# A change to a kernel

A Trainium2 kernel in raw Bass. Each change is traced through the code before it is run; then its result is given, and at the end why.

## The inputs

From the reference program:

~~~python
D_MODEL = 1024
BATCH = 1
SEQ = 256
DEPTH = 2
CHUNK = 64
D_HEAD = 64
QBLOCK = 128
ROPE_THETA = 10000.0
EPS = 1e-6
A_HEADS = 4
A_DV = 2 * D_HEAD
B_HEADS = 8
B_LOOKBACK = 8
B_BAND = (B_LOOKBACK + 1) * CHUNK
B_MAX_REL = 256
B_REL_SIZE = CHUNK + B_MAX_REL
C_HEADS = 4
C_DV = 2 * D_HEAD
N_BRANCH = 3
D_FF = 2816
A_QK = A_HEADS * 2 * D_HEAD
A_V = A_HEADS * A_DV
B_QKV = B_HEADS * D_HEAD
C_QK = C_HEADS * D_HEAD
C_V = C_HEADS * C_DV
SPLITS = (A_QK, A_QK, A_V, B_QKV, B_QKV, B_QKV, C_QK, C_QK, C_V, C_V, N_BRANCH * D_MODEL)
IN_COLS = sum(SPLITS)
DEPTH_2 = 1
GRID_W = 64
CTX_LEN = 256
D_MIX = D_MODEL
F_WIDTH = D_MIX // 4
N_FGROUPS = 4
FGROUP_DIM = F_WIDTH // N_FGROUPS
SSD_WIDTH = D_MIX - F_WIDTH
SSD_HEAD_DIM = 64
SSD_HEADS = SSD_WIDTH // SSD_HEAD_DIM
SSD_GROUPS = 4
HEADS_PER_GROUP = SSD_HEADS // SSD_GROUPS
D_STATE = 128
BC_WIDTH = SSD_GROUPS * D_STATE
CONV_DIM = SSD_WIDTH + 2 * BC_WIDTH
D_CONV = 7
CHUNK_2 = 128
XBC_OFF = F_WIDTH + SSD_WIDTH
def setup_inputs(seed=0):
    out = dict(first_inputs(seed))
    for name, value in second_inputs(seed + 1).items():
        if name != "x":
            out[name + "_2"] = value
    return out
def setup_inputs(seed=0):
    import zlib
    import numpy as np
    out = dict(_drawn_inputs(seed))
    spreads = {}
    factors = {'ffn1_norm': 3.332,
     'a_q_norm': 4.504,
     'a_k_norm': 4.52,
     'a_lambda_q1': 4.159,
     'a_subln': 4.328,
     'b_q_norm': 8.0,
     'b_k_norm': 8.0,
     'c_out_norm': 16.975,
     'ffn2_norm': 4.953,
     'b_ada_2': 13.679,
     'g_post_mix_2': 23.712,
     'g_post_ffn_2': 23.832,
     'conv_b_2': 46.529,
     'd_skip_2': 46.222,
     'g_ssd_2': 23.336,
     'a_lambda_q2': 3.685,
     'b_rel_bias': 3.731,
     'ctx_2': 8.0,
     'c_ctx_2': 7.156,
     'g_pre_mix_2': 7.481,
     'g_pre_ffn_2': 6.224,
     'a_log_2': 3.793}
    for name, (base, spread) in spreads.items():
        noise = np.random.default_rng([zlib.crc32(name.encode()), seed]).standard_normal(out[name].shape)
        drawn = base * np.exp(spread * noise) if base else spread * noise
        out[name] = __import__('jax').numpy.asarray(drawn.astype(out[name].dtype))
    for name, factor in factors.items():
        out[name] = (out[name] * factor).astype(out[name].dtype)
    return out
~~~

## The kernel

This version passes the check below. Parts that the changes do not touch are left out, as marked.

~~~python
import math
from contextlib import ExitStack
import numpy as np
import concourse.bass as bass
from concourse import mybir
F32 = mybir.dt.float32
F32R = mybir.dt.float32r
ALU = mybir.AluOpType
ACT = mybir.ActivationFunctionType
AX = mybir.AxisListType
P = 128
D = 1024
KT = D // P
S = 256
ST = S // P
DEPTH = 2
# ... lines 17 to 22 left out
SLAB = BLK * P
FFN_SLABS = 3 * FI
NGRP = 9
PROJ0 = FFN_SLABS
GATE0 = PROJ0 + 2 * NGRP
NGATE = 12
BR0 = GATE0 + NGATE
WOUT0 = BR0 + 6
FFN20 = WOUT0 + 4
LAYER_SLABS = FFN20 + FFN_SLABS
WIN20 = 0
WIN2_SLABS = 12
WOUT20 = WIN20 + WIN2_SLABS
FFN30 = WOUT20 + 4
BLOCK2_SLABS = FFN30 + FFN_SLABS
N_SLABS = DEPTH * LAYER_SLABS + BLOCK2_SLABS
NS = 5
# ... lines 40 to 47 stand in the diff
    for g in range(N_SLABS):
        order.append((False, g))
        l, pos = divmod(g, LAYER_SLABS)
# ... lines 51 to 57 stand in the diff
    return order
STREAM = weight_stream()
PLACE = {g: i for i, (is_ada, g) in enumerate(STREAM) if not is_ada}
ADA_PLACE = {a: i for i, (is_ada, a) in enumerate(STREAM) if is_ada}
SPLITS = {g: sum(1 for h in range(g + 1) if PLACE[h] % NS == PLACE[g] % NS) for g in PLACE}
def at_least(eng, sem, n):
    if n > 0:
        eng.wait_ge(sem, n)
# ... lines 66 to 69 left out
        self.eng, self.sem, self.n = eng, sem, 0
    def done(self, ins):
        self.n += 1
        ins.then_inc(self.sem, 1)
        self.eng.wait_ge(self.sem, self.n)
# ... lines 75 to 99 left out
RB = 258
def build_program(nc, t):
    ctx = ExitStack()
    base = [1280]
    def at(name, shape, dtype, offset):
        return nc.alloc_sbuf_tensor_at(name, shape, dtype, offset=offset)
    def sb(name, shape, dtype=F32):
        size = 4 * int(np.prod(shape[1:]))
        base[0] += (size + 31) // 32 * 32
        return at(name, shape, dtype, base[0] - (size + 31) // 32 * 32)
# ... lines 110 to 113 left out
    assert ring0 % 256 == 0
    raw = sb("raw", [P, NS, SLAB])
    wlo = at("wlo", [P, NS, SLAB], F32R, ring0)
    whi = sb("whi", [P, NS, SLAB], F32R)
    xT = sb("xT", [P, KT, S])
    gains_all = sb("gains_all", [P, 3 * DEPTH * KT])
    hhi0 = operand_base()
    hhi = sb("hhi", [P, KT, S], F32R)
    hlo = sb("hlo", [P, KT, S], F32R)
    ident = sb("ident", [P, P])
# ... lines 124 to 129 stand in the diff
    t_gate = at("t_gate", [P, 512], F32, f0)
# ... lines 131 to 139 left out
    rscale = sb("rscale", [P, RB])
    g0 = operand_base()
    gate_sig = sb("gate_sig", [P, 3 * KT, S])
    relbias = at("relbias", [P, BH, S], F32, g0 + 4 * 2 * KT * S)
    a0 = base[0]
    qkA = sb("qkA", [P, ST, 2, 512])
# ... lines 146 to 148 left out
    b0 = base[0]
    qkB = sb("qkB", [P, ST, 2, 512])
    y_b = at("y_b", [P, ST, 512], F32, b0)
    c0 = base[0]
    qkC = sb("qkC", [P, ST, 2, 256])
    t0 = base[0]
    tmp = sb("tmp", [P, 2, 1024])
    score0 = at("score0", [P, 8, P], F32, t0 + 4096)
    sq = at("sq", [P, KT, S], F32, t0)
    for first in (hhi0, g0, a0, c0, t0, base[0]):
        assert first % 256 == 192, first
    hid_hi, hid_lo = ([at(f"hid_{part}{b}", [P, 2, S], F32R, at_b + 2048 * j) for b, at_b in enumerate((c0, base[0]))]
                      for j, part in enumerate(("hi", "lo")))
    qkT = sb("qkT", [P, 8, S])
    sqB = at("sqB", [P, 2, 1024], F32, base[0])
    pT = sb("pT", [P, 16, P])
# ... lines 165 to 168 left out
    assert v0 % 256 == 192
    h1hi = sb("h1hi", [P, KT, S], F32R)
    h1lo = sb("h1lo", [P, KT, S], F32R)
    vA, vB, vC, gC = (at(name, [P, ST, 512], F32, hhi0 + 4096 * j) for j, name in enumerate(("vA", "vB", "vC", "gC")))
    m_hi = at("m_hi", [P, KT, S], F32R, hhi0)
    m_lo = at("m_lo", [P, KT, S], F32R, hhi0 + 8192)
    pv = sb("pv", [P, PVN])
    rope_cos = sb("rope_cos", [P, ST, HD])
    rope_sin = sb("rope_sin", [P, ST, HD])
    cosg = sb("cosg", [P, ST, 2, HD])
    sing = sb("sing", [P, ST, 2, HD])
    decay = sb("decay", [P, CH, S])
    small = sb("small", [P, 256])
    assert base[0] <= 229344, base[0]
    spare = [g0]
    def over(name, shape, dtype=F32):
        size = 4 * int(np.prod(shape[1:]))
        spare[0] += size
        return at(name, shape, dtype, spare[0] - size)
# ... lines 188 to 192 left out
    spare[0] = (spare[0] + 31) // 32 * 32
    seg = over("seg", [P, 2, 2, 3, P])
    assert spare[0] <= a0
    yw = at("yw", [P, XC, S], F32, spare[0] - 6144)
# ... lines 197 to 202 left out
    spare[0] = a0
# ... lines 204 to 212 left out
    d0 = spare[0]
# ... lines 214 to 219 left out
    hs0 = spare[0]
    gated = at("gated", [P, KT, S], F32, d0)
    hstate = over("hstate", [P, 2, 2, 768])
    zex = at("zex", [P, XC, S], F32, hs0 + 6144)
    small2 = over("small2", [P, 1000])
    assert spare[0] <= 229344, spare[0]
# ... lines 226 to 231 stand in the diff
        return small2[:, sm_at[0] - n:sm_at[0]]
# ... lines 233 to 239 left out
    ps = ctx.enter_context(nc.psum_tensor("ps", [P, 8, 512], F32))
    ps_flat = ps[:, :, :].rearrange("p b n -> p (b n)")
    def sem(name):
        return ctx.enter_context(nc.semaphore(name))
# ... lines 244 to 247 left out
    const_landed = sem("const_landed")
# ... lines 249 to 260 left out
        sem(n) for n in ("gate_scaled", "gate_evac", "sig_ready", "hid_ready", "hid_hi_ready", "hid_lo_ready"))
# ... lines 262 to 265 left out
    att_free = sem("att_free")
# ... lines 267 to 277 left out
    act_step = sem("act_step")
# ... lines 279 to 285 stand in the diff
    dtT_ready, dt_tok_done = sem("dtT_ready"), sem("dt_tok_done")
# ... lines 287 to 291 left out
    sums_done, tail_exp_ready = sem("sums_done"), sem("tail_exp_ready")
# ... lines 293 to 299 left out
    NATT = 17
    TA, SA1, SA0, TB, WA, PVA, SB1, SB0, TC, WB1, PVB1, WB0, PVB0, SC, PVC, TYAB, TYC = range(NATT)
    def slab_used(eng, g):
# ... lines 303 to 308 stand in the diff
        else:
            slab_used(eng, BLOCK2_0 + WIN20 + c // 2)
# ... lines 311 to 314 left out
    def _(sp):
# ... lines 316 to 319 left out
        def load(g):
            while loaded[0] <= PLACE[g]:
# ... lines 322 to 325 left out
                sp.dma_start(raw[:, slot, :], t["w"][i]).then_inc(landed[slot], 16)
                loaded[0] += 1
        for l in range(DEPTH):
            first = l * LAYER_SLABS
            for pos in range(LAYER_SLABS):
                if pos == PROJ0 - 6:
                    at_least(sp, y_ready, 3 * l)
                    sp.dma_start(pv[:, :], t["pv"][l]).then_inc(pv_landed, 16)
                if pos == PROJ0 + 2:
                    at_least(sp, br_evac, 6 * l)
                    sp.dma_start(relbias[:, :, :], t["relbias"][l]).then_inc(bias_landed, 16)
                if l == DEPTH - 1 and pos == FFN20 + 8:
                    sp.wait_ge(m_ready, 2 * DEPTH)
                    for dst, src in ((ctxT, "ctx"), (dft_tok, "dft_tok"), (dft_chan, "dft_chan"), (tri, "tri"), (pc, "pc")):
                        sp.dma_start(dst.ap(), t[src]).then_inc(tables_landed, 16)
                load(first + pos)
        for pos in range(BLOCK2_SLABS):
            load(BLOCK2_0 + pos)
# ... lines 344 to 348 left out
    def _(pool):
        step = Steps(pool, pool_step)
        def cut_lo(g):
            slot = PLACE[g] % NS
            pool.wait_ge(hi_done[slot], SPLITS[g])
            pool.tensor_tensor(wlo[:, slot, :], raw[:, slot, :], whi[:, slot, :].bitcast(F32),
                               ALU.subtract).then_inc(lo_done[slot], 1)
        for n in range(NF3):
            for j in range(1, 4):
                pool.wait_ge(sq_ready, 4 * n + j + 1)
                ins = pool.tensor_tensor(sq[:, 0:2, :], sq[:, 0:2, :], sq[:, 2 * j:2 * j + 2, :], ALU.add)
# ... lines 360 to 366 left out
        for pos in range(WIN20 + 2, WOUT20):
            cut_lo(BLOCK2_0 + pos)
            for c in (2 * (pos - WIN20 - 3), 2 * (pos - WIN20 - 3) + 1):
# ... lines 370 to 376 left out
        for pos in range(WOUT20, FFN30 + 2):
            cut_lo(BLOCK2_0 + pos)
    @block.scalar
    def _(act):
        step = Steps(act, act_step)
        def cut_hi(g):
            if g >= N_SLABS:
                return
            slot = PLACE[g] % NS
            act.wait_ge(landed[slot], 16 * (PLACE[g] // NS + 1))
            act.activation(whi[:, slot, :], raw[:, slot, :], ACT.Copy).then_inc(hi_done[slot], 1)
# ... lines 388 to 397 left out
        def sigmoid(v):
# ... lines 399 to 404 stand in the diff
            act.activation(rsq0[:, 0:width], rsq0[:, 0:width], ACT.Exp, scale=-0.5).then_inc(rsq_ready, 1)
        def ffn(g0, f):
# ... lines 407 to 409 left out
            def hidden_hi(i):
# ... lines 411 to 413 left out
                act.activation(hid_hi[i % 2][:, :, :], t_hid[:, :], ACT.Copy).then_inc(hid_hi_ready, 1)
# ... lines 415 to 426 left out
        act.dma_start(cvec[:, :], t["cvec"]).then_inc(cvec_landed, 16)
        act.dma_start(ones[:, :], t["ones"]).then_inc(ones_landed, 16)
        for dst, src in ((ident, "ident"), (rope_cos, "rope_cos"),
                         (rope_sin, "rope_sin"), (decay, "decay")):
            act.dma_start(dst.ap(), t[src]).then_inc(const_landed, 16)
# ... lines 432 to 436 left out
        for l in range(DEPTH):
# ... lines 438 to 445 left out
            if l == 0:
                act.wait_ge(c_low, 1)
                sigmoid(csilu[:, :]).then_inc(c_sig, 1)
# ... lines 449 to 461 left out
            def group(g):
# ... lines 463 to 475 left out
            def evacuate(stage, dst, banks):
                act.wait_ge(att_full, l * NATT + stage + 1)
                act.activation(dst, ps_flat[:, 2048:2048 + banks], ACT.Copy).then_inc(att_free, 1)
# ... lines 479 to 517 left out
            group(7)
# ... lines 519 to 521 left out
            group(8)
# ... lines 523 to 555 left out
            act.wait_ge(att_full, l * NATT + TYAB + 1)
            act.activation(yT_hi[:, 0:8, :], ps_flat[:, 2048:4096], ACT.Copy).then_inc(yT_hi_ready, 1)
# ... lines 558 to 561 left out
            gate_exp(11)
            cut_hi(m + 34)
# ... lines 564 to 569 stand in the diff
                act.wait_ge(m_ready, 2 * l + half + 1)
                act.activation(m_hi[:, 4 * half:4 * half + 4, :], merged[:, 4 * half:4 * half + 4, :],
                               ACT.Copy).then_inc(m_hi_ready, 1)
# ... lines 573 to 575 left out
            split_piece(n + 2, 0)
            split_piece(n + 2, 1)
# ... lines 578 to 583 stand in the diff
            ffn(m, 2 * l + 1)
        act.wait_ge(tables_landed, 16 * 5)
# ... lines 586 to 590 left out
        b2 = BLOCK2_0
# ... lines 592 to 594 left out
        cut_hi(b2 + WIN20 + 2)
        rsqrt2(0, 512)
        for k in range(KT):
            act.wait_ge(h32_ready, k + 2)
            act.activation(hx_hi[:, k, :], h32[:, k, :], ACT.Copy).then_inc(hx_hi_ready, 1)
# ... lines 600 to 603 left out
        for p in range(WIN2_SLABS):
            for c in (2 * p, 2 * p + 1):
                if 1 <= c <= NCONV:
                    conv_exps(c - 1)
# ... lines 608 to 614 stand in the diff
            if p == 3:
                act.wait_ge(dt_u, 1)
                act.activation(dln, dabs, ACT.Ln).then_inc(dt_ln, 1)
        act.wait_ge(sums_done, 1)
        act.activation(tail_exp, ps[:, 6, 128:224], ACT.Exp).then_inc(tail_exp_ready, 1)
        act.wait_ge(dft1_done, 1)
        act.activation(w1[:, :, :], ps_flat[:, 0:1024], ACT.Copy).then_inc(w1_ready, 1)
        act.wait_ge(z_low, 1)
        sigmoid(zex[:, :, :]).then_inc(z_sig, 1)
        for j in range(10):
            act.wait_ge(tok_done, j + 1)
            dst = xs_tok[:, :, j * P:(j + 1) * P] if j < XC else b_tok[:, :, (j - XC) * P:(j - XC + 1) * P]
            act.activation(dst, ps[:, 4 + j % 2, :].rearrange("p (t n) -> p t n", n=P), ACT.Copy).then_inc(tok_ready, 1)
        act.wait_ge(dft2_done, 1)
        act.activation(ycat[:, 0:2, :], ps[:, 2, :], ACT.Copy).then_inc(dft_ready, 1)
        act.wait_ge(states_done, 2)
        for k in range(8):
            act.wait_ge(bc_done, k + 1)
            if k >= 2:
                act.wait_ge(y_step, k - 1)
# ... lines 635 to 642 stand in the diff
        act.wait_ge(dft_ready, 1)
        act.activation(hhi[:, 0:2, :], ycat[:, 0:2, :], ACT.Copy).then_inc(ycat_hi_ready, 1)
        rsqrt2(1, S)
        for j in range(1, 4):
            act.wait_ge(y_normed, j)
            act.activation(hhi[:, 2 * j:2 * j + 2, :], ycat[:, 2 * j:2 * j + 2, :], ACT.Copy).then_inc(ycat_hi_ready, 1)
        cut_hi(b2 + WOUT20 + 4)
        cut_hi(b2 + WOUT20 + 5)
        for j in range(4):
            slab_used(act, b2 + WOUT20 + j)
            act.activation(sq[:, 2 * j:2 * j + 2, :], ps[:, 4 + j, :], ACT.Square).then_inc(sq2_ready, 1)
        rsqrt2(2, S)
        cut_hi(b2 + FFN30 + 2)
# ... lines 656 to 659 left out
        for j in range(4):
            act.wait_ge(gx_ready, j + 1)
            act.activation(hhi[:, 2 * j:2 * j + 2, :], gx[:, j % 2, :], ACT.Copy).then_inc(h_hi_ready, 1)
        cut_hi(b2 + FFN30 + 3)
        ffn(b2 + FFN30, 2 * DEPTH)
        for j in range(4):
            if j < 3:
                act.wait_ge(acc_done, 3 * 2 * DEPTH + j + 1)
            else:
                slab_used(act, b2 + FFN30 + FFN_SLABS - 1)
# ... lines 670 to 672 left out
    def _(pe):
        def weights(g):
# ... lines 675 to 689 stand in the diff
            pe.matmul(out, w_lo, hi, start=False, stop=False, skip_group_check=skip)
            return pe.matmul(out, w_hi, lo, start=False, stop=stop, skip_group_check=skip)
        def token_sums(n, token_major):
            bank = 6 if token_major else 7
# ... lines 694 to 696 left out
            for k in range(2):
                ins = pe.matmul(ps[:, bank, 0:S], ones[:, :], sq[:, k, :], start=(k == 0), stop=(k == 1))
            if token_major:
                for tt in range(ST):
                    for k in range(2):
                        ins = pe.matmul(ps[:, bank, S + tt:S + tt + 1], sq[:, k, tt * P:(tt + 1) * P],
                                        ones[:, 0:1], start=(k == 0), stop=(k == 1))
            ins.then_inc(ssum_done, 1)
        def ffn(g0, f, n, h_hi, h_lo):
            def chunk(g, bank):
                slot = weights(g)
                for c in range(2):
                    for k in range(KT):
                        ins = block3(ps[:, bank, c * S:(c + 1) * S], slot, c * KT + k, h_hi[:, k, :],
# ... lines 711 to 722 left out
            at_least(pe, gate_evac, f * FI)
            at_least(pe, hid_ready, f * FI)
            for j in range(4):
                pe.wait_ge(h_lo_ready, 4 * n + j + 1)
                for half in range(2):
                    slot = weights(g0 + half) if j == 0 else PLACE[g0 + half] % NS
                    for c in range(2):
                        for k in (2 * j, 2 * j + 1):
                            ins = block3(ps[:, 4 + half, c * S:(c + 1) * S], slot, c * KT + k, h_hi[:, k, :], h_lo[:, k, :],
# ... lines 732 to 737 stand in the diff
                if i >= 2:
                    pe.wait_ge(gate_evac, f * FI + i - 1)
                elif f in (1, 3):
                    pe.wait_ge(mods_evac, f // 2 + 1)
# ... lines 742 to 758 left out
        for l in range(DEPTH):
# ... lines 760 to 762 left out
            def group(g):
                if g >= 2:
                    pe.wait_ge(proj_evac, NGRP * l + g - 1)
                for half in range(2):
                    slot = weights(m + PROJ0 + 2 * g + half)
                    for kk in range(4):
                        k = 4 * half + kk
                        if g == 0 and kk % 2 == 0:
                            pe.wait_ge(h_lo_ready, 4 * (n + 1) + k // 2 + 1)
                        w_hi, w_lo = (w[:, slot, kk * 512:(kk + 1) * 512] for w in (whi, wlo))
# ... lines 773 to 781 left out
            def stage(k):
                at_least(pe, att_free, l * NATT + k)
            def transposes(k, tiles):
                for j, tile in enumerate(tiles):
                    ins = pe.transpose(ps_flat[:, 2048 + j * P:2048 + (j + 1) * P], tile, ident[:, :])
# ... lines 787 to 796 left out
            def gate_slab(k):
                bank = (k + 2) % 4
# ... lines 799 to 821 left out
            if l == 0:
                pe.wait_ge(const_landed, 64)
# ... lines 824 to 896 left out
            stage(TYAB)
            pe.wait_ge(y_ready, 3 * l + 2)
            transposes(TYAB, [y[:, tt, c * P:(c + 1) * P] for y in (y_a, y_b) for c in range(4) for tt in range(ST)])
            gate_slab(10)
# ... lines 901 to 912 stand in the diff
                    stage(NATT)
                if q >= 2:
                    pe.wait_ge(br_evac, 6 * l + q - 1)
                slot = weights(m + BR0 + q)
                for mm in range(4):
                    c = (q % 2) * 1024 + mm * S
                    for k in range(4):
                        kk = 4 * (q // 2) + k
                        ins = block3(ps_flat[:, c:c + S], slot, mm * 4 + k, yT_hi[:, kk, :], yT_lo[:, kk, :],
                                     start=(k == 0), stop=(k == 3))
                ins.then_inc(used[slot], 1)
            def wout(q, half):
                slot = weights(m + WOUT0 + q) if half == 0 else PLACE[m + WOUT0 + q] % NS
                pe.wait_ge(m_lo_ready, 2 * l + half + 1)
                for c in range(2):
                    for k in range(4 * half, 4 * half + 4):
                        ins = block3(ps[:, q, c * S:(c + 1) * S], slot, c * KT + k, m_hi[:, k, :],
# ... lines 930 to 944 stand in the diff
        def sums2(k, count, bank, src, waits):
            for j in range(count):
                if j % (count // len(waits)) == 0:
                    pe.wait_ge(sq2_ready, waits[j // (count // len(waits))])
                ins = pe.matmul(ps[:, bank, 0:src.shape[2]], ones[:, :], src[:, j, :],
                                start=(j == 0), stop=(j == count - 1))
            ins.then_inc(sum2_done, 1)
        pe.wait_ge(tables_landed, 16 * 5)
        pe.wait_ge(hid_ready, 2 * DEPTH * FI)
        sums2(0, KT, 3, sq2[:, :, :], [1])
        def projection(c):
            width = 512 if c <= 10 else S
            slot = weights(BLOCK2_0 + WIN20 + c // 2)
# ... lines 958 to 975 left out
        LE, GE, GT, LT = (tri[:, j, :] for j in range(4))
# ... lines 977 to 983 stand in the diff
                    ins = pe.transpose(ps[:, 5, 24 * j:24 * j + 24], dtT[0:24, j * P:(j + 1) * P], ident[0:24, 0:24])
                ins.then_inc(dt_tok_done, 1)
            if c == 10:
# ... lines 987 to 992 left out
                for q, terms in enumerate(sums):
                    for j, (lhs, rhs) in enumerate(terms):
                        ins = pe.matmul(ps[:, 6, 128 + 12 * q:140 + 12 * q], lhs, rhs, start=(j == 0),
                                        stop=(j == len(terms) - 1))
                ins.then_inc(sums_done, 1)
        pe.wait_ge(uz_evac, 8)
        for tt in range(ST):
            for ch in range(2):
                ins = pe.matmul(ps[:, tt, ch * S:(ch + 1) * S], ycat[:, ch, tt * P:(tt + 1) * P], dft_chan[:, :, :],
                                start=True, stop=True)
        ins.then_inc(dft1_done, 1)
        for j in range(10):
# ... lines 1005 to 1008 left out
            for q in range(4):
                ins = pe.transpose(ps[:, 4 + j % 2, q * P:(q + 1) * P], src[:, q * P:(q + 1) * P], ident[:, :])
# ... lines 1011 to 1017 left out
                                    start=(tt == 0 and part == 0), stop=(tt == 1 and part == 1))
# ... lines 1019 to 1024 stand in the diff
                tok = slice(tt * P, (tt + 1) * P)
                ins = pe.matmul(ps[:, 6 + tt, g * P:(g + 1) * P], b_t[:, g, tok], c_t[:, g, tok], start=True, stop=True)
        ins.then_inc(cb_done, 1)
        def state(d, g, tiles):
            bank, col = tiles[0] + 2 * d + g // 2, (g % 2) * S
            pairs = tiles[1]
            for j, (lhs, rhs) in enumerate(pairs):
                ins = pe.matmul(ps[:, bank, col:col + 192], lhs[:, g * P:(g + 1) * P], rhs[:, g * 192:(g + 1) * 192],
# ... lines 1033 to 1046 left out
        ins.then_inc(states_done, 1)
        def decay_sums(k):
# ... lines 1049 to 1054 stand in the diff
                ins = pe.matmul(ps[:, 6 + d, 0:3 * P], ones[:, :], rows, start=True, stop=True)
            ins.then_inc(bc_done, 1)
        pe.wait_ge(h1_ready, 1)
        decay_sums(0)
# ... lines 1059 to 1064 stand in the diff
            for j in range(3):
# ... lines 1066 to 1068 left out
                for d in range(2):
                    carried = hstate[:, d, (tt if d == 0 else 1 - tt), cols]
# ... lines 1071 to 1076 stand in the diff
            for c in range(2):
# ... lines 1078 to 1086 left out
        ffn(BLOCK2_0 + FFN30, 2 * DEPTH, NF3, hhi, hlo)
        sums2(4, KT, 6, sq[:, :, :], [13, 14, 15, 16])
    @block.vector
    def _(dve):
        step = Steps(dve, dve_step)
        done = step.done
        def tt_(out, a, b, op):
            return dve.tensor_tensor(out, a, b, op)
        def newton(v, r0, s, out):
            done(tt_(s, r0, r0, ALU.mult))
            done(tt_(s, s, v, ALU.mult))
            done(dve.tensor_scalar(s, s, -0.5, 1.5, ALU.mult, ALU.add))
            return tt_(out, r0, s, ALU.mult)
        def cut_lo(g):
# ... lines 1101 to 1104 left out
            tt_(wlo[:, slot, :], raw[:, slot, :], whi[:, slot, :].bitcast(F32), ALU.subtract).then_inc(lo_done[slot], 1)
        def token_scale(n, width):
            bank = 6 if width == RB else 7
            dve.wait_ge(ssum_done, n + 1)
            dve.tensor_scalar(var[:, 0:width], ps[:, bank, 0:width], 1.0 / D, EPS, ALU.mult, ALU.add)\
               .then_inc(var_ready, 1)
# ... lines 1111 to 1120 stand in the diff
                ins = dve.scalar_tensor_tensor(h1lo[:, k, :], xT[:, k, :], gains_all[:, n * KT + k:n * KT + k + 1],
                                               h1hi[:, k, :].bitcast(F32), ALU.mult, ALU.subtract)
# ... lines 1123 to 1132 left out
        def add_ffn(g0, f):
            def update(j):
# ... lines 1135 to 1139 left out
                dve.scalar_tensor_tensor(x2, ps[:, j, :], 0.5, x2, ALU.mult, ALU.add).then_inc(x_ready, 1)
            return update
        def ffn(g0, f):
            r2b = rscale[:, 0:S].unsqueeze(1).to_broadcast([P, 2, S])
            pair = "p (a b) -> p a b"
            def gate(i):
                bank = 4 + 2 * (i % 2)
                slab_used(dve, g0 + 3 * i - 1 if i else g0)
                tt_(t_gate[:, :].rearrange(pair, a=2), ps[:, bank, :].rearrange(pair, a=2), r2b, ALU.mult)\
# ... lines 1149 to 1152 left out
            def up(i):
                bank = 5 + 2 * (i % 2)
# ... lines 1155 to 1157 left out
                tt_(t_hid[:, :], ps[:, bank, :], t_up[:, :], ALU.mult).then_inc(hid_ready, 1)
# ... lines 1159 to 1179 left out
        dve.tensor_scalar(csilu[:, :], cvec[:, :], LOWEST, None, ALU.max).then_inc(c_low, 1)
# ... lines 1181 to 1184 left out
        for l in range(DEPTH):
# ... lines 1186 to 1190 left out
            cut_lo(m + 3)
# ... lines 1192 to 1198 stand in the diff
            cut_lo(m + 2)
# ... lines 1200 to 1204 left out
            dve.wait_ge(const_landed, 64)
# ... lines 1206 to 1210 left out
            dve.tensor_reduce(lam_v, prod, AX.X, ALU.add).then_inc(lam_ready, 1)
# ... lines 1212 to 1222 left out
            done(tt_(lam, lam, lam_init, ALU.add))
            def small_rsqrt(k, width, scale):
                dve.wait_ge(step.sem, step.n)
                dve.tensor_scalar(small[:, 0:width], small[:, 0:width], scale, EPS, ALU.mult, ALU.add)\
# ... lines 1227 to 1230 left out
            def head_norm(k, qk, squares):
# ... lines 1232 to 1234 left out
                done(dve.tensor_reduce(small[:, 0:32], squares[:, :, :].rearrange("p a (h d) -> p (a h) d", d=HD), AX.X, ALU.add))
# ... lines 1236 to 1270 left out
            def score_max(k, stage, score, keys, bias):
                dve.wait_ge(att_full, l * NATT + stage + 1)
# ... lines 1273 to 1277 left out
                ins.then_inc(att_free, 1)
                dve.wait_ge(att_free, l * NATT + stage + 1)
# ... lines 1280 to 1331 left out
            dve.wait_ge(att_free, l * NATT + PVA + 1)
# ... lines 1333 to 1341 left out
            def b_out(stage, tt, r):
                dve.wait_ge(att_full, l * NATT + stage + 1)
                split_h = "p (j c d) -> p j c d"
                inv = small[:, r:r + 8].rearrange("p (c j) -> p j c", c=2).unsqueeze(3).to_broadcast([P, 4, 2, HD])
                tt_(y_b[:, tt, :].rearrange(split_h, j=4, c=2), ps[:, 4, :].rearrange(split_h, j=4, c=2),
                    inv, ALU.mult).then_inc(att_free, 1)
# ... lines 1348 to 1363 left out
            dve.wait_ge(att_full, l * NATT + SC + 1)
# ... lines 1365 to 1370 left out
            ins.then_inc(att_free, 1)
# ... lines 1372 to 1374 left out
            dve.wait_ge(att_free, l * NATT + PVC + 1)
# ... lines 1376 to 1381 left out
            def transposed_lo(j, a, b):
                dve.wait_ge(yT_hi_ready, 2 * l + j + 1)
                tt_(yT_lo[:, a:b, :].rearrange("p a b -> p (a b)"), ps_flat[:, 2048:2048 + (b - a) * S],
                    yT_hi[:, a:b, :].rearrange("p a b -> p (a b)").bitcast(F32), ALU.subtract)\
                    .then_inc(att_free, 1)
# ... lines 1387 to 1393 left out
            for q in range(6):
                branch, half = q // 2, q % 2
                slab_used(dve, m + BR0 - PROJ0 + q)
# ... lines 1397 to 1401 left out
                else:
                    tt_(g, part, g, ALU.mult).then_inc(br_evac, 1)
                    dve.wait_ge(br_evac, 6 * l + q + 1)
                    ins = tt_(mg, mg, g, ALU.add)
# ... lines 1406 to 1420 left out
            wout0 = l * LAYER_SLABS + WOUT0
            def add_mixer(j):
                slab_used(dve, wout0 + j)
                x2 = xT[:, 2 * j:2 * j + 2, :].rearrange("p a b -> p (a b)")
                tt_(x2, x2, ps[:, j, :], ALU.add).then_inc(x_ready, 1)
# ... lines 1426 to 1434 left out
            add_mixer(3)
# ... lines 1436 to 1443 stand in the diff
            update(j)
# ... lines 1445 to 1447 left out
        def norm2_start(k, bank, width, channels):
            dve.wait_ge(sum2_done, k + 1)
            dve.tensor_scalar(var2[:, 0:width], ps[:, bank, 0:width], 1.0 / channels, EPS, ALU.mult, ALU.add)\
# ... lines 1451 to 1454 left out
        def norm2(k, bank, width, channels):
            norm2_start(k, bank, width, channels)
            norm2_end(k, width)
        def normalise(first, last):
            for k in range(first, last):
                for v, src in enumerate((xT, ctxT)):
                    ins = tt_(h32[:, k, v * S:(v + 1) * S], src[:, k, :], r2[:, v * S:(v + 1) * S], ALU.mult)
            done(ins)
# ... lines 1463 to 1471 stand in the diff
        done(dve.tensor_scalar(amix, mods[:, KT:2 * KT, :], 1.0, None, ALU.add))
        done(tt_(amix, amix, vec2("g_pre_mix").unsqueeze(2).to_broadcast([P, KT, 2]), ALU.mult))
        for k in range(KT):
            for v in range(2):
                h = h32[:, k, v * S:(v + 1) * S]
                ins = dve.tensor_scalar(h, h, amix[:, k, v:v + 1], mods[:, k, v:v + 1], ALU.mult, ALU.add)
# ... lines 1478 to 1482 left out
        def conv(j):
# ... lines 1484 to 1489 left out
            done(dve.tensor_scalar(dst[:, 0:width], src[:, 0:width], conv_w[:, j, half:half + 1], conv_b[:, j:j + 1],
                                   ALU.mult, ALU.add))
            x_src, x_dst = (v[:, 0:S].rearrange("p (r n) -> p r n", n=ROW) for v in (src, dst))
            for d in (-3, -2, -1, 1, 2, 3):
# ... lines 1494 to 1496 left out
                ins = dve.scalar_tensor_tensor(to, x_src[:, :, lo + d:ROW + hi + d], w, to, ALU.mult, ALU.add)
                if width == 512:
                    to = dst[:, S + lo:512 + hi]
                    ins = dve.scalar_tensor_tensor(to, src[:, S + lo + d:512 + hi + d], w, to, ALU.mult, ALU.add)
# ... lines 1501 to 1507 left out
        for j in range(NCONV):
            conv(j)
            if j == 2:
                dve.wait_ge(dt_tok_done, 1)
                done(tt_(dv.rearrange("p (t n) -> p t n", n=24), ps[:, 5, 0:96].rearrange("p (t n) -> p t n", n=24),
                         vec2("dt_bias").unsqueeze(1).to_broadcast([P, 4, 24]), ALU.add))
                dve.scalar_tensor_tensor(dabs, dv, -1.0, dv, ALU.mult, ALU.max).then_inc(dt_abs, 1)
            if j == 4:
                dve.wait_ge(dt_exp, 1)
                dve.tensor_scalar(dabs, du, 1.0, None, ALU.add).then_inc(dt_u, 1)
            if j == 6:
                dve.wait_ge(dt_ln, 1)
                done(dve.tensor_scalar(dabs, dabs, -1.0, None, ALU.add))
                done(dve.tensor_scalar(dt_, dabs, 0.0, None, ALU.is_equal))
                tt_(dabs, dabs, dt_, ALU.add)
                done(tt_(dln, dln, dt_, ALU.add))
# ... lines 1524 to 1526 left out
                done(dve.scalar_tensor_tensor(dt_, dv, 0.0, dln, ALU.max, ALU.add))
                dve.wait_ge(a_exp, 1)
# ... lines 1529 to 1535 stand in the diff
        done(tt_(ycat[:, 2:, :], ycat[:, 2:, :], zex[:, :, :], ALU.mult))
        dve.wait_ge(sums_done, 1)
        dve.wait_ge(tail_exp_ready, 1)
# ... lines 1539 to 1561 left out
        def state_of(bank):
            return ps[:, bank:bank + 2, :].rearrange("p b (g n) -> p (b g) n", n=S)[:, :, 0:192]
# ... lines 1564 to 1572 left out
        for d in range(2):
            ins = tt_(by_group(hstate[:, d, 1, :]), by_group(hstate[:, d, 1, :]), state_of(4 + 2 * d), ALU.add)
# ... lines 1575 to 1604 left out
        for j in range(XC // 2):
            for m in (2 * j, 2 * j + 1):
                ins = dve.scalar_tensor_tensor(yw[:, m, :], xs_t[:, m, 0:S], vec2("d_skip")[:, m:m + 1],
                                               ps_flat[:, m * S:(m + 1) * S], ALU.mult, ALU.add)
            done(ins)
            y2 = ycat[:, 2 * j + 2:2 * j + 4, :]
# ... lines 1611 to 1617 stand in the diff
        done(tt_(gffn, mods[:, 5 * KT:6 * KT, 0], vec2("g_post_ffn"), ALU.mult))
        norm2_end(1, S)
# ... lines 1620 to 1632 left out
        def gated_add(banks, gate, signal):
            for j in range(4):
# ... lines 1635 to 1639 left out
                tt_(x2, x2, gated[:, 2 * j:2 * j + 2, :], ALU.add).then_inc(signal, 1)
# ... lines 1641 to 1649 left out
        for j in range(4):
# ... lines 1651 to 1656 left out
            for c in range(2):
                k = 2 * j + c
                g_ = gx[:, j % 2, c * S:(c + 1) * S]
                ins = dve.tensor_scalar(g_, g_, affn[:, k:k + 1], mods[:, 3 * KT + k, 0:1], ALU.mult, ALU.add)
# ... lines 1661 to 1664 left out
        cut_lo(BLOCK2_0 + FFN30 + 2)
        cut_lo(BLOCK2_0 + FFN30 + 3)
        ffn(BLOCK2_0 + FFN30, 2 * DEPTH)
# ... lines 1668 to 1670 left out
def slab_blocks(w, chunks_first=True):
    k, m = w.shape[0] // P, w.shape[1] // P
    b = w.reshape(k, P, m, P)
    order = (1, 2, 0, 3) if chunks_first else (1, 0, 2, 3)
    return b.transpose(order).reshape(P, k * m // BLK, SLAB).transpose(1, 0, 2)
def ffn_stream(gate, up, down):
    g, u = slab_blocks(gate), slab_blocks(up)
    d = slab_blocks(down, chunks_first=False)
# ... lines 1679 to 1683 left out
def wide_slabs(w):
    return list(w.reshape(2, 4, P, 512).transpose(0, 2, 1, 3).reshape(2, P, SLAB))
def cols_on_partitions(v):
    return v.reshape(-1, P).T
def layer_stream(a, l):
# ... lines 1689 to 1691 left out
    for name in ("aq", "ak", "bq", "bk", "av", "cqk", "bv", "cv", "cg"):
        out += wide_slabs(w[:, start[name]:start[name] + 512])
    out += list(slab_blocks(w[:, 4608:]))
    for name in ("w_branch_a", "w_branch_b", "w_branch_c"):
        out += list(slab_blocks(a[name][l]))
    out += list(slab_blocks(a["w_out"][l]))
    out += ffn_stream(a["ffn2_w_gate"][l], a["ffn2_w_up"][l], a["ffn2_w_down"][l])
    assert len(out) == LAYER_SLABS
    return out
def block2_stream(a):
# ... lines 1702 to 1705 left out
    out = list(slab_blocks(cols))
    out += list(slab_blocks(a["w_out_2"][0]))
    out += ffn_stream(a["w_gate_2"][0], a["w_up_2"][0], a["w_down_2"][0])
    assert len(out) == BLOCK2_SLABS
    return out
def lay_out(a):
    f = np.float32
    out = {"x": a["x"][0].T.reshape(KT, P, S).transpose(1, 0, 2)}
    slabs = []
# ... lines 1715 to 1721 stand in the diff
    swap = np.r_[HD // 2:HD, 0:HD // 2]
    rows = []
    for l in range(DEPTH):
# ... lines 1725 to 1730 left out
    out["pv"] = np.broadcast_to(np.stack(rows)[:, None, :], (DEPTH, P, PVN))
# ... lines 1732 to 1749 left out
    row, col = np.arange(P)[:, None], np.arange(P)[None, :]
    out["tri"] = np.stack([row <= col, row >= col, row > col, row < col], axis=1).astype(f)
    rep = lambda v: np.broadcast_to(v.reshape(1, -1), (P, v.size))
    out["cvec"] = np.stack([cols_on_partitions(a["c_2"][0]), cols_on_partitions(a["c_ctx_2"])], axis=2).reshape(P, -1)
# ... lines 1754 to 1759 left out
    out["ident"] = np.eye(P, dtype=f)
# ... lines 1761 to 1775 left out
~~~

## The check

Each version is built for the chip and then run in the instruction-level simulator with its race detector on. The run must end, and the outputs must be finite and agree with the reference within bounds. A version can fail by a data race, a semaphore race, a deadlock, NaN or inf, wrong values, a read of memory that it has not written, or a refusal by the build. The simulator fills memory that was never written with NaN and refuses most reads of bytes that still belong to an earlier tile.

## Change 1, to the kernel above

~~~diff
--- before.py
+++ after.py
@@ -40,8 +40,9 @@
 BLOCK2_0 = DEPTH * LAYER_SLABS
 NF3 = 3 * DEPTH
 N_ADA = 24
-ADA_LAYER = 6
-ADA_AT = (GATE0 + 11, GATE0 + 11, BR0 + 2, BR0 + 5, WOUT0 + 1, WOUT0 + 2)
+ADA_LAYER = 4
+ADA_AT = (GATE0 + 11, BR0 + 2, BR0 + 5, WOUT0 + 2)
+ADA_AT2 = tuple(range(WIN2_SLABS)) + 4 * (WIN2_SLABS - 1,)
 def weight_stream():
     order = []
     ada = 0
@@ -51,7 +52,7 @@
         if l < DEPTH:
             count = ADA_AT.count(pos)
         else:
-            count = int(g - BLOCK2_0 < WIN2_SLABS)
+            count = ADA_AT2.count(g - BLOCK2_0)
         order += [(True, ada + i) for i in range(count)]
         ada += count
     assert ada == N_ADA
@@ -124,6 +125,8 @@
     ones = sb("ones", [P, P])
     cvec = sb("cvec", [P, 2 * KT])
     csilu = sb("csilu", [P, 2 * KT])
+    c_pad = sb("c_pad", [P, KT, 32])
+    sel = sb("sel", [P, 2])
     mods_raw = sb("mods_raw", [P, 2 * N_ADA, 2])
     f0 = base[0]
     base[0] += 8192
@@ -226,6 +229,8 @@
     hx_hi = at("hx_hi", [P, KT, 512], F32R, hhi0)
     xs_tok = at("xs_tok", [P, 4, 768], F32, hhi0)
     w1 = at("w1", [P, ST, 512], F32, hhi0 + 12288)
+    ada_rows = [at(f"ada_rows{j}", [P, 2, 512], F32, first)
+                for j, first in enumerate((b0 + 4096, hs0, hhi0 + 12288))]
     sm_at = [0]
     def part2(n):
         sm_at[0] += n
@@ -279,7 +284,7 @@
     tables_landed = sem("tables_landed")
     c_low, c_sig, c_ready = sem("c_low"), sem("c_sig"), sem("c_ready")
     z_low, z_sig = sem("z_low"), sem("z_sig")
-    mods_evac = sem("mods_evac")
+    mods_evac, mods_summed, rows_evac = sem("mods_evac"), sem("mods_summed"), sem("rows_evac")
     sq2_ready, sum2_done, var2_ready, rsq2_ready = (sem(n) for n in ("sq2_ready", "sum2_done", "var2_ready", "rsq2_ready"))
     h32_ready, hx_hi_ready, hx_lo_ready = sem("h32_ready"), sem("hx_hi_ready"), sem("hx_lo_ready")
     proj2_done = sem("proj2_done")
@@ -303,6 +308,8 @@
         eng.wait_ge(used[PLACE[g] % NS], PLACE[g] // NS + 1)
     def ada_used(eng, a):
         eng.wait_ge(used[ADA_PLACE[a] % NS], ADA_PLACE[a] // NS + 1)
+    def ada_row(group):
+        return ada_rows[0 if group < 2 * DEPTH else 1 if group < 10 else 2][:, group % 2, :]
     def wait_chunk(eng, c):
         if c % 2 == 0 and c < 22:
             eng.wait_ge(proj2_done, c // 2 + 1)
@@ -399,6 +406,11 @@
             step.done(act.activation(v, v, ACT.Exp, scale=-1.0))
             step.done(act.activation(v, v, ACT.Ln, bias=1.0))
             return act.activation(v, v, ACT.Exp, scale=-1.0)
+        def ada_evacuate(group, bank):
+            ada_used(act, 2 * group + 1)
+            if group >= 2:
+                act.wait_ge(mods_summed, group - 1)
+            act.activation(ada_row(group), ps[:, bank, :], ACT.Copy).then_inc(rows_evac, 1)
         def token_rsqrt(n, width):
             act.wait_ge(var_ready, n + 1)
             step.done(act.activation(rsq0[:, 0:width], var[:, 0:width], ACT.Ln))
@@ -564,6 +576,7 @@
             cut_hi(m + 35)
             act.wait_ge(att_full, l * NATT + TYC + 1)
             act.activation(yT_hi[:, 8:12, :], ps_flat[:, 2048:3072], ACT.Copy).then_inc(yT_hi_ready, 1)
+            ada_evacuate(2 * l, 6)
             cut_hi(m + 36)
             cut_hi(m + 37)
             for half in range(2):
@@ -578,6 +591,7 @@
             cut_hi(m + 1)
             split_piece(n + 2, 2)
             split_piece(n + 2, 3)
+            ada_evacuate(2 * l + 1, 7)
             cut_hi(m + 2)
             cut_hi(m + 3)
             token_rsqrt(n + 2, S)
@@ -608,7 +622,10 @@
                 elif 15 <= c < 23:
                     wait_chunk(act, c)
                     act.activation(ycat[:, c - 15, :], ps[:, c % 4, 0:S], ACT.Copy).then_inc(uz_evac, 1)
-            cut_hi(b2 + WIN20 + p + 3)
+            if 3 <= p + 2 < WIN2_SLABS:
+                cut_hi(b2 + WIN20 + p + 2)
+            if p % 2 == 1:
+                ada_evacuate(2 * DEPTH + p // 2, 7)
             if p == 2:
                 act.wait_ge(dt_abs, 1)
                 act.activation(du, dabs, ACT.Exp, scale=-1.0).then_inc(dt_exp, 1)
@@ -635,8 +652,10 @@
             for bank, dst, signal in ((6, ce, ce_exp), (4, seg, seg_exp)):
                 act.activation(dst[:, k % 2, :, :, :].rearrange("p d h n -> p d (h n)"), ps[:, bank:bank + 2, 0:384],
                                ACT.Exp).then_inc(signal, 1)
-            if k == 0:
-                cut_hi(b2 + WOUT20 + 3)
+            if k in (3, 7):
+                ada_evacuate(10 + k // 4, 3)
+            if k % 2 == 1:
+                cut_hi(b2 + WOUT20 + k // 2)
         for j in range(XC // 2):
             act.wait_ge(y_gated, j + 1)
             act.activation(yw[:, 2 * j:2 * j + 2, :], ycat[:, 2 * j + 2:2 * j + 4, :], ACT.Square).then_inc(sq2_ready, 1)
@@ -675,15 +694,21 @@
             slot = PLACE[g] % NS
             pe.wait_ge(lo_done[slot], SPLITS[g])
             return slot
-        def ada(a, bank, col):
+        def ada(a, bank):
             slot = ADA_PLACE[a] % NS
             pe.wait_ge(landed[slot], 16 * (ADA_PLACE[a] // NS + 1))
-            for c in range(2):
-                for k in range(KT):
-                    b = c * KT + k
-                    ins = pe.matmul(ps[:, bank, col + 2 * c:col + 2 * c + 2], raw[:, slot, b * P:(b + 1) * P],
-                                    csilu[:, 2 * k:2 * k + 2], start=(k == 0), stop=(k == KT - 1))
+            for kk in range(4):
+                k = 4 * (a % 2) + kk
+                ins = pe.matmul(ps[32 * kk:32 * kk + 32, bank, :], c_pad[:, k, :], raw[:, slot, kk * 512:(kk + 1) * 512],
+                                start=(a % 2 == 0), stop=(a % 2 == 1), tile_position=(0, 32 * kk))
             ins.then_inc(used[slot], 1)
+        def ada_sum(group, bank, col):
+            pe.wait_ge(rows_evac, group + 1)
+            row = ada_row(group)
+            for j in range(4):
+                ins = pe.matmul(ps[:, bank, col + 2 * j:col + 2 * j + 2], row[:, j * P:(j + 1) * P], sel[:, :],
+                                start=True, stop=True)
+            ins.then_inc(mods_summed, 1)
         def block3(out, slot, b, hi, lo, start, stop, skip=False):
             w_hi, w_lo = (w[:, slot, b * P:(b + 1) * P] for w in (whi, wlo))
             pe.matmul(out, w_hi, hi, start=start, stop=False, skip_group_check=skip)
@@ -732,6 +757,9 @@
                                          start=(c == 0 and k == 0), stop=(k == KT - 1), skip=True)
                     if j == 3:
                         ins.then_inc(used[slot], 1)
+            if f in (1, 3):
+                ada_sum(f - 1, 7, S)
+                ada_sum(f, 7, S + 8)
             if n < NF3:
                 token_sums(n, False)
             for i in range(1, FI):
@@ -901,12 +929,12 @@
             gate_slab(11)
             stage(TYC)
             pe.wait_ge(c_ready, 1)
-            ada(ADA_LAYER * l, 6, 0)
-            ada(ADA_LAYER * l + 1, 6, 4)
+            pe.wait_ge(att_free, l * NATT + TYAB + 1)
+            ada(ADA_LAYER * l, 6)
             pe.wait_ge(gsig_scaled, NGATE * l + NGATE)
             for q in range(6):
                 if q == 3:
-                    ada(ADA_LAYER * l + 2, 6, 8)
+                    ada(ADA_LAYER * l + 1, 6)
                     pe.wait_ge(y_ready, 3 * l + 3)
                     transposes(TYC, [y_c[:, tt, c * P:(c + 1) * P] for c in range(4) for tt in range(ST)])
                 if q == 4:
@@ -930,15 +958,14 @@
                                      m_lo[:, k, :], start=(c == 0 and k == 0), stop=(k == KT - 1), skip=True)
                 if half == 1:
                     ins.then_inc(used[slot], 1)
-            ada(ADA_LAYER * l + 3, 6, 12)
+            ada(ADA_LAYER * l + 2, 7)
             wout(0, 0)
             wout(1, 0)
             wout(0, 1)
             wout(1, 1)
-            ada(ADA_LAYER * l + 4, 6, 16)
             wout(2, 0)
             wout(2, 1)
-            ada(ADA_LAYER * l + 5, 6, 20)
+            ada(ADA_LAYER * l + 3, 7)
             wout(3, 0)
             wout(3, 1)
             ffn(m + FFN20, 2 * l + 1, n + 2, h1hi, h1lo)
@@ -977,7 +1004,10 @@
         for c in range(23):
             projection(c)
             if c % 2 == 1 or c == 22:
-                ada(2 * ADA_LAYER + c // 2, 7, 4 * (c // 2))
+                p = c // 2
+                if p >= 2 and p % 2 == 0:
+                    ada_sum(2 * DEPTH + p // 2 - 1, 6, S + 8 * (p // 2 - 1))
+                ada(DEPTH * ADA_LAYER + p, 7)
             if c == 2:
                 pe.wait_ge(dtT_ready, 1)
                 for j in range(4):
@@ -1019,6 +1049,7 @@
         ins.then_inc(dft2_done, 1)
         pe.wait_ge(conv_silu, NCONV)
         pe.wait_ge(tail_exp_ready, 1)
+        ada_sum(9, 6, S + 8 * 5)
         pe.wait_ge(mods_evac, DEPTH + 1)
         for tt in range(ST):
             for g in range(NG):
@@ -1049,6 +1080,8 @@
             pe.wait_ge(rows_ready, k + 1)
             if k >= 1:
                 pe.wait_ge(seg_exp, k)
+            if k == 6:
+                ada_sum(10, 4, 3 * P)
             for d, between in enumerate((GT, LT)):
                 rows = dA_rows[:, k % 2, d, :, :]
                 pe.matmul(ps[:, 4 + d, 0:3 * P], between, rows, start=True, stop=True)
@@ -1059,6 +1092,8 @@
         pe.wait_ge(xdt_ready, 1)
         for k in range(8):
             tt, g = k // NG, k % NG
+            if k % 2 == 0:
+                ada(20 + k // 2, 3)
             if k < 7:
                 decay_sums(k + 1)
             pe.wait_ge(factors_ready, k + 1)
@@ -1071,6 +1106,7 @@
                     pe.matmul(out, carried, ce[:, k % 2, d, j, :], start=(d == 0), stop=False)
                     ins = pe.matmul(out, xdt[:, tt, d, cols], seg[:, k % 2, d, j, :], start=False, stop=(d == 1))
             ins.then_inc(y_step, 1)
+        ada_sum(11, 4, 3 * P + 8)
         sums2(1, XC, 3, yw[:, :, :], [2, 3, 4])
         for q in range(4):
             slot = weights(BLOCK2_0 + WOUT20 + q)
@@ -1111,10 +1147,10 @@
             dve.wait_ge(rsq_ready, n + 1)
             newton(var[:, 0:width], rsq0[:, 0:width], rsq1[:, 0:width], rscale[:, 0:width]).then_inc(r_ready, 1)
             dve.wait_ge(r_ready, n + 1)
-        def mods_out(first, slabs, bank):
-            ada_used(dve, first // 2 + slabs - 1)
-            dve.tensor_copy(mods_raw[:, first:first + 2 * slabs, :],
-                            ps[:, bank, 0:4 * slabs].rearrange("p (m v) -> p m v", v=2)).then_inc(mods_evac, 1)
+        def mods_out(group, count, bank, col):
+            dve.wait_ge(mods_summed, group + count)
+            dve.tensor_copy(mods_raw[:, 4 * group:4 * (group + count), :],
+                            ps[:, bank, col:col + 8 * count].rearrange("p (m v) -> p m v", v=2)).then_inc(mods_evac, 1)
         def low(n, j):
             dve.wait_ge(h_hi_ready, 4 * n + j + 1)
             for k in (2 * j, 2 * j + 1):
@@ -1192,7 +1228,13 @@
             token_scale(n, S)
             if l == 0:
                 dve.wait_ge(c_sig, 1)
-                tt_(csilu[:, :], csilu[:, :], cvec[:, :], ALU.mult).then_inc(c_ready, 1)
+                done(dve.memset(c_pad[:, :, :], 0.0))
+                tt_(c_pad[:, :, 0:2], csilu[:, :].rearrange("p (k v) -> p k v", v=2),
+                    cvec[:, :].rearrange("p (k v) -> p k v", v=2), ALU.mult)
+                dve.wait_ge(const_landed, 64)
+                done(tt_(sel[:, :], ident[:, 0:2], ident[:, 32:34], ALU.add))
+                done(tt_(sel[:, :], sel[:, :], ident[:, 64:66], ALU.add))
+                tt_(sel[:, :], sel[:, :], ident[:, 96:98], ALU.add).then_inc(c_ready, 1)
             ffn(m, 2 * l)
             split(n + 1, add_ffn(m, 2 * l))
             m += PROJ0
@@ -1436,8 +1478,8 @@
             low(n + 2, 3)
             cut_lo(m + 2)
             cut_lo(m + 3)
-            mods_out(2 * ADA_LAYER * l, ADA_LAYER, 6)
             token_scale(n + 2, S)
+            mods_out(2 * l, 2, 7, S)
             ffn(m, 2 * l + 1)
         update = add_ffn(DEPTH * LAYER_SLABS - FFN_SLABS, 2 * DEPTH - 1)
         for j in range(4):
@@ -1463,9 +1505,9 @@
         b_ada = vec2("b_ada").unsqueeze(2).to_broadcast([P, 6 * KT, 2])
         def modulation(first, last):
             m = slice(first, last)
-            dve.wait_ge(mods_evac, DEPTH + int(last > 3 * KT))
+            dve.wait_ge(mods_evac, DEPTH + (2 if last > 2 * KT else 0))
             done(tt_(mods[:, m, :], mods_raw[:, m, :], b_ada[:, m, :], ALU.add))
-        modulation(0, 3 * KT)
+        modulation(0, 2 * KT)
         norm2_start(0, 3, 512, D)
         norm2_end(0, 512)
         normalise(0, 8)
@@ -1529,7 +1571,7 @@
                 dve.scalar_tensor_tensor(dA.rearrange("p (t n) -> p t n", n=24), dt_.rearrange("p (t n) -> p t n", n=24),
                                          -1.0, aexp.unsqueeze(1).to_broadcast([P, 4, 24]), ALU.mult, ALU.mult)\
                    .then_inc(dA_ready, 1)
-        mods_out(4 * ADA_LAYER, 2 * ADA_LAYER, 7)
+        mods_out(2 * DEPTH, 6, 6, S)
         dve.wait_ge(uz_evac, 8)
         dve.tensor_scalar(zex[:, :, :], ycat[:, 2:, :], LOWEST, None, ALU.max).then_inc(z_low, 1)
         dve.wait_ge(z_sig, 1)
@@ -1611,7 +1653,8 @@
             tt_(y2, y2, yw[:, 2 * j:2 * j + 2, :], ALU.mult).then_inc(y_gated, 1)
         dve.wait_ge(y_gated, XC // 2)
         norm2_start(1, 3, S, 768)
-        modulation(3 * KT, 6 * KT)
+        mods_out(10, 2, 4, 3 * P)
+        modulation(2 * KT, 6 * KT)
         done(dve.tensor_scalar(affn, mods[:, 4 * KT:5 * KT, 0], 1.0, None, ALU.add))
         tt_(affn, affn, vec2("g_pre_ffn"), ALU.mult)
         tt_(gmix, mods[:, 2 * KT:3 * KT, 0], vec2("g_post_mix"), ALU.mult)
@@ -1715,7 +1758,7 @@
     for l in range(DEPTH):
         slabs += layer_stream(a, l)
     slabs += block2_stream(a)
-    ada = slab_blocks(a["w_ada_2"][0])
+    ada = sum((wide_slabs(a["w_ada_2"][0][:, 512 * g:512 * (g + 1)]) for g in range(N_ADA // 2)), [])
     out["w"] = np.stack([ada[i] if is_ada else slabs[i] for is_ada, i in STREAM])
     out["gains"] = np.concatenate([cols_on_partitions(a[name][l]) for l in range(DEPTH)
                                    for name in ("ffn1_norm", "mix_norm", "ffn2_norm")], axis=1)
~~~

### Trace

1. The diff, in order.
- Constants: ADA_LAYER 6 to 4, ADA_AT four places, new ADA_AT2.
- SBUF: `c_pad` (1024 B), `sel` (8 B, padded to 32), `ada_rows` at b0+4096, hs0, hhi0+12288.
- Semaphores `mods_summed`, `rows_evac`; helper `ada_row`.
- ScalarE: `ada_evacuate`, called at layer bank 6, layer bank 7, block 2 bank 7, scan bank 3; `cut_hi` placement moves.
- TensorE: `ada` with four column tiles, `ada_sum`, their calls.
- VectorE: `mods_out`, `c_pad`/`sel` building, `modulation` split at 2*KT.
- Host: `wide_slabs` for ada.

2. Stream count. Layers: 4 each, 8 in all. ADA_AT2 is 0..11 plus four of 11, 16 entries. 8+16 = 24 = N_ADA. TensorE uses: layer 0..3 and 4..7; projection DEPTH*4+p for p = 0..11 gives 8..19; scan 20+k//2 for k = 0,2,4,6 gives 20..23. Each slab is used once.

3. Ring order. NS = 5. Do block 2 loads block the stream? After slab WIN20+11 come ada 19..23 (the five entries at position 11), then WOUT20 slabs. Ada 20..23 are consumed in the scan, WOUT20+q afterwards. A slot is reloaded only after its previous holder is used, on the printed pattern. Ada 19 sits five places before the slab after ada 23, WOUT20+0. WOUT20+0 thus takes ada 19's slot, WOUT20+1 ada 20's, +2 ada 21's, +3 ada 22's, FFN30+0 ada 23's.

4. ScalarE `cut_hi` in the scan: at k = 1 WOUT20+0, k = 3 +1, k = 5 +2, k = 7 +3. The cut of +1 needs ada 20 (scan k = 0) done: met. +2 needs ada 21 (k = 2): met by k = 5. +3 needs ada 22 (k = 4): met. Does the ScalarE wait at k = 3, `ada_evacuate(10,3)` on ada 21, block TensorE? TensorE issues ada 21 at the top of k = 2, before `decay_sums(3)`; ScalarE's k = 3 exponentials already need that. At k = 7 the wait is ada 23, issued at the top of k = 6. Both hold.
Later `cut_hi(WOUT20+4)`, that is FFN30+0, needs ada 23: done.

5. Projection ScalarE cuts: previously p+3, now p+2 when 3 <= p+2 < 12, so WIN20+3..11; WIN20+2 was cut earlier. Each slab 0..11 is cut once, given that 0 and 1 are cut in left-out lines. WOUT20+0..2 used to be cut at p = 9..11 and +3 at k = 0; all four are now cut in the scan. Can the p+2 cut hang? WIN20+p+2 follows ada 8+p+1, so order is s0 a8 s1 a9 s2 a10 ... . s(p+2) reuses the slot of the entry five earlier, a(8+p-1), used by TensorE after projection c = 2(p-1)+1. ScalarE's loop at p handles c up to 2p+1. TensorE needs s(p) and then s(p+1), cut in earlier trips. No cycle.

6. Pool's `cut_lo` for positions 2..11 and WOUT20.. to FFN30+1 follows hi_done; it runs in order with convolution work between. TensorE's scan needs no weights, so a Pool wait for WOUT20+0 matters only if Pool work needed before the scan follows it. The printed loop after it is only `for pos in range(WOUT20, FFN30 + 2): cut_lo`. However, inside the WIN loop cut_lo stops at 11, so nothing waits there for WOUT. Closed.

7. Layer banks. `ada(4l, 6)` writes bank 6, all 512 columns, with start on even a, then `ada(4l+1, 6)` with start False. Bank 6 was in the attention region: ps_flat 2048..4095 are banks 4..7. The added wait `att_free >= l*NATT + TYAB + 1` covers TYAB's transposes, evacuated across 2048:4096. TYC transposes use 2048..3071, banks 4 and 5. gate_slab uses `(k + 2) % 4`, banks 0..3. Branch products: c up to 2047, banks 0..3. Bank 6 is thus free until `ada_evacuate(2l, 6)`. Does ScalarE's position deadlock? It follows the TYC evacuation, which is after ada 4l+1 at q == 3 in TensorE order. Fine.
`stage(TYC)` waits att_free of l*NATT+TYC = +16, and TYAB is 15, so TYAB+1 = 16: the same threshold, redundant.

8. Bank 7 in the layer: `ada(4l+2, 7)` and `ada(4l+3, 7)` around wout, which writes banks 0..3. Evacuated by `ada_evacuate(2l+1, 7)`. It sits after split_piece(n+2, 3), which needs add_mixer(3), after wout(3,·). ffn then starts: its j loop uses banks 4 and 5 (`4 + half`), then `ada_sum(f-1, 7, S)` in bank 7 columns 256..271, ordered by rows_evac >= group+1, so after the evacuation of bank 7. For f = 1: groups 0 and 1; f = 3: groups 2 and 3. Then `token_sums(n, False)` writes bank 7 columns 0..255. VectorE's `token_scale` reads bank 7 after ssum_done, then `mods_out(2l,2,7,S)` reads columns 256..271. ada_sum is before token_sums on TensorE, so no bank collision. The next bank 7 write is the `up` product at i = 1 (bank 5+2). The code waits `elif f in (1,3): mods_evac >= f//2+1`, values 1 and 2; this sits in the i loop for i < 2, and mods_out is issued before VectorE's ffn. Bank 6 is i = 1's gate, untouched by ada_sum. Good.

Does a start=True of `ada_sum` for j clear bits of the bank? Each group is one matmul, so nothing accumulates. token_sums uses closed groups later.

9. `ada` accumulates over a even and odd with start on even: four column tiles at partitions 32*kk, each its own quadrant, so one first_mm per quadrant. The even call gives k = kk (0..3), odd k = 4+kk. The host slab is wide_slabs: reshape(2,4,P,512) of rows, transposed to (2,P,4,512): half a%2, block kk. Indices match. Output rows 32kk+v, v = 0,1 are real, the rest zeros from c_pad. `sel` sums identity columns 0:2, 32:34, 64:66, 96:98: row 32kk+v selects v. ada_sum: out[p, v] = sum over rows of row[r, j*128+p]*sel[r,v]. Correct; mods_raw index 4*group + j matches column 512*group+128j.

10. `c_pad`: memset is waited by done, then the product, then sel. The product has no increment of its own; c_ready is on the last sel addition. Does c_ready cover the product? Between them stand two `done` waits on VectorE instructions issued later. The Trainium skill states strict FIFO for VectorE. c_ready's increment comes from the third later instruction, issued after completions of two later ones; completion order in a FIFO queue puts the product first. The code also uses `ins` of a loop's last as completion. `const_landed` 64 equals four DMAs, one threshold, met in full. Fine. In-place adds of sel are each waited.

11. Rows storage. Group <4 uses b0+4096, 4096 bytes [2,512] : qkB's second half (qkB is 8192 B; y_b takes the first 4096). TYAB reads y_b only; the score stages read qkB earlier via transposes. ada_evacuate(2l) follows TYC. The next writer is layer 1's qkB, after ffn sums (group 1's read is at ffn f=1). Layer 1's group() evacuation follows TensorE projection products later in TensorE order. Group 3's row, b0+4096, in block 2: over tensors from a0 start writes there. DMA into ctxT, dft_tok, ... happens at l = 1, `sp.wait_ge(m_ready, 2*DEPTH)`, whose layout lines are left out. m_ready 4 precedes ada_evacuate(3). a0 to b0 is qkA 8192 plus left-out lines; b0+4096 may lie under one of these tables. Are those bytes overwritten early? SP issues the tables after `load(FFN20+7)`, which refills the slot five places back, FFN20+2. TensorE first uses that slab at i = 1, after both `ada_sum` calls, and the Trainium skill's TensorE page has matmuls complete in program order. The refill's own wait is in left-out lines; with it the suspicion closes.

12. Block 2 VectorE against TensorE, around group 9. `mods_out(2 * DEPTH, 6, 6, S)` waits `mods_summed` >= group+count = 4+6 = 10. Increments: groups 0..3 give 4; projection p = 2,4,6,8,10 give groups 4..8, reaching 9. The tenth is only `ada_sum(9, 6, S + 8 * 5)`, placed after `pe.wait_ge(conv_silu, NCONV)` and `tail_exp_ready`, hence after the `for j in range(10)` transposes and dft2. The old wait needed only ada slabs in the projection loop.

VectorE issues `z_low` after this mods_out. ScalarE, in order: tail_exp, w1, `act.wait_ge(z_low, 1)`, sigmoid, and only then the ten tok evacuations with tok_ready.

Can TensorE get through ten transposes without ScalarE? They alternate over banks 4 and 5, `ps[:, 4 + j % 2, ...]`, so j = 2 rewrites bank 4, which only ScalarE's first tok copy empties. The wait itself is in lines 1005 to 1008, left out, but the printed bank reuse requires one on tok_ready >= 1. TensorE then stops at j = 2, ScalarE at z_low, VectorE at mods_summed 10 with the value 9.

13. Remaining places. Scan bank 3 is clear of the y outputs in banks 0..2; `ada_sum(10)` follows seg_exp 6, and `ada_sum(11)` follows rows_evac 12, which ScalarE signals after its k = 7 exponentials. Bank 6's `ada_sum(8)` precedes ada 19, whose evacuation precedes tail_exp on ScalarE. No race shows there.

14. Weighing. The layer and scan paths hold. The cycle VectorE (mods_summed 10) to TensorE (tok_ready) to ScalarE (z_low) to VectorE exists on every schedule, since each queue is in order. The one unprinted link is the tok_ready wait; without it the same place would be a bank race. A hang is the forecast.

Verdict before the run: it deadlocks (chance of passing: 6 in 100).

### Result

The version failed with a data race.

~~~text
PsumBankConflict: PSUM bank conflict (core 0): PE WRITE(ps) and the earlier Activation READ(ps) both use PSUM bank 7, partitions 0-31, and nothing orders them: the earlier instruction is Activation instruction #282 and engine PE is only synchronized with Activation instructions through #280.
Prior Instruction I-1379 : ACT Activation wait:S[slab_used0]>=16 out=[dt.float32@ada_rows0_146_set+512:[[1024, 128], [1, 512]]] in=[dt.float32@ps_set+3584:[[4096, 128], [1, 512]], 0, 1, 0] func=ActivationFunctionType.Copy  update:S[rows_evac]++1
Current Instruction I-6245 :  PE Matmult wait:S[rows_evac]>=1 out=[dt.float32@ps_set+3840:[[4096, 128], [1, 2]]] in=[dt.float32@sel_61_set:[[2, 128], [1, 2]], dt.float32@ada_rows0_146_set:[[1024, 128], [1, 128]]] start_tensor_calc=True stop_tensor_calc=True tile_size=(128, 128) tile_position=(0, 0) 
~~~

## Why change 1 failed

Another version passed the same check. Against the failing version:

~~~diff
--- before.py
+++ after.py
@@ -230,7 +230,8 @@
     xs_tok = at("xs_tok", [P, 4, 768], F32, hhi0)
     w1 = at("w1", [P, ST, 512], F32, hhi0 + 12288)
     ada_rows = [at(f"ada_rows{j}", [P, 2, 512], F32, first)
-                for j, first in enumerate((b0 + 4096, hs0, hhi0 + 12288))]
+                for j, first in enumerate((b0 + 4096, spare[0]))]
+    assert spare[0] + 4096 <= 229344
     sm_at = [0]
     def part2(n):
         sm_at[0] += n
@@ -309,7 +310,7 @@
     def ada_used(eng, a):
         eng.wait_ge(used[ADA_PLACE[a] % NS], ADA_PLACE[a] // NS + 1)
     def ada_row(group):
-        return ada_rows[0 if group < 2 * DEPTH else 1 if group < 10 else 2][:, group % 2, :]
+        return ada_rows[int(group >= 2 * DEPTH)][:, group % 2, :]
     def wait_chunk(eng, c):
         if c % 2 == 0 and c < 22:
             eng.wait_ge(proj2_done, c // 2 + 1)
@@ -697,6 +698,8 @@
         def ada(a, bank):
             slot = ADA_PLACE[a] % NS
             pe.wait_ge(landed[slot], 16 * (ADA_PLACE[a] // NS + 1))
+            if a % 2 == 0:
+                at_least(pe, rows_evac, a // 2)
             for kk in range(4):
                 k = 4 * (a % 2) + kk
                 ins = pe.matmul(ps[32 * kk:32 * kk + 32, bank, :], c_pad[:, k, :], raw[:, slot, kk * 512:(kk + 1) * 512],
@@ -758,6 +761,7 @@
                     if j == 3:
                         ins.then_inc(used[slot], 1)
             if f in (1, 3):
+                pe.wait_ge(rows_evac, f + 1)
                 ada_sum(f - 1, 7, S)
                 ada_sum(f, 7, S + 8)
             if n < NF3:
@@ -1025,6 +1029,8 @@
                         ins = pe.matmul(ps[:, 6, 128 + 12 * q:140 + 12 * q], lhs, rhs, start=(j == 0),
                                         stop=(j == len(terms) - 1))
                 ins.then_inc(sums_done, 1)
+        pe.wait_ge(tail_exp_ready, 1)
+        ada_sum(9, 6, S + 8 * 5)
         pe.wait_ge(uz_evac, 8)
         for tt in range(ST):
             for ch in range(2):
@@ -1049,7 +1055,6 @@
         ins.then_inc(dft2_done, 1)
         pe.wait_ge(conv_silu, NCONV)
         pe.wait_ge(tail_exp_ready, 1)
-        ada_sum(9, 6, S + 8 * 5)
         pe.wait_ge(mods_evac, DEPTH + 1)
         for tt in range(ST):
             for g in range(NG):
~~~

The conflict is in bank 7. `ada_evacuate(2 * l + 1, 7)` has ScalarE read all of bank 7; the message shows it as `ps_set+3584` (7 × 512) into `ada_rows0+512`, the row of group 1. TensorE's next bank 7 write is `ada_sum(f - 1, 7, S)` in `ffn`, at offset 3840 = 3584 + 256.

Its guard is `pe.wait_ge(rows_evac, group + 1)`. For f = 1 the group is 0, so the wait is `rows_evac` >= 1, as printed. The value 1 means only that group 0 has been copied, and that copy reads bank 6. Group 1's copy of bank 7 produces 2. The `h_lo_ready` waits do not help: ScalarE issues `split_piece(n + 2, 3)` before this copy. That is likely why TensorE is known to be past #280 but not #282. For f = 3 the waits are 3 and 4, with the same gap (not run).

`pe.wait_ge(rows_evac, f + 1)` ahead of both sums waits for 2, then 4, so both copies are finished. This cures the fault.

The message names one bank and the partitions of one quadrant, and the Trainium skill's PSUM page gives the rule: two engines must not touch one bank and quadrant at once, even at different columns. The page measured TensorE writes against ScalarE reads raising an error and returning wrong data, so an overlap harms a chip.

The trace in hindsight. Step 8 went wrong. It found the right pair, then closed it with "ordered by rows_evac >= group+1, so after the evacuation of bank 7". The group number was not put in. `ada_sum(f - 1, 7, S)` with f = 1 waits for 1, which the bank 6 evacuation of step 7 already supplies. The sum reads a row copied from bank 6 but writes bank 7, so its wait covers its input and not its output. Both calls and both bank numbers are printed. Step 13's "No race shows there" is also unsafe for the scan: `ada(22, 3)` at k = 4 starts over bank 3, and no printed wait puts it after ScalarE's `ada_evacuate(10, 3)`, because `seg_exp` 4 is signalled before that copy (not run). The passing version adds `at_least(pe, rows_evac, a // 2)` to `ada`, which is 11 there. Step 14's "The layer and scan paths hold" inherits both errors.

The cycle of step 12 lies in block 2, later than this stop, so the failing version did not reach it (not run). Its arithmetic holds: `mods_out(2 * DEPTH, 6, 6, S)` needs 10, while the sums before the transposes give 9. The passing version lacks it: `ada_sum(9, 6, S + 8 * 5)` now follows `tail_exp_ready`, ahead of the transposes.

To carry over. When a matmul reads a buffer copied out of one PSUM bank and writes another bank, put the real count into its wait and check that it covers the last reader of the written bank as well as the input.
